# A change to a kernel

A Trainium2 kernel in raw Bass. Each change is traced through the code before it is run; then its result is given, and at the end why.

## The inputs

From the reference program:

~~~python
D_MODEL = 1024
BATCH = 1
SEQ = 256
DEPTH = 2
GRID_W = 64
CTX_LEN = 256
HEAD_DIM = 64
ATT_WIDTH = D_MODEL // 2
ML_WIDTH = D_MODEL // 4
POOL_WIDTH = D_MODEL - ATT_WIDTH - ML_WIDTH
MIX_WIDTH = ATT_WIDTH + ML_WIDTH + POOL_WIDTH
ATT_HEADS = ATT_WIDTH // HEAD_DIM
ATT_KV_HEADS = ATT_HEADS // 4
KV_WIDTH = ATT_KV_HEADS * HEAD_DIM
ML_HEADS = ML_WIDTH // HEAD_DIM
POOL_WINDOWS = (2, 4, 8, 16)
POOL_GROUPS = len(POOL_WINDOWS)
POOL_GROUP_DIM = POOL_WIDTH // POOL_GROUPS
N_GATES = 4 * ML_HEADS
IN_SPLITS = (ATT_WIDTH, KV_WIDTH, KV_WIDTH, ML_WIDTH, ML_WIDTH, ML_WIDTH, ML_WIDTH, N_GATES, POOL_WIDTH)
IN_WIDTH = sum(IN_SPLITS)
IN_OFFSETS = tuple(int(o) for o in np.cumsum(IN_SPLITS)[:-1])
D_FF = -(-8 * D_MODEL // (3 * 256)) * 256
Q_BLOCK = 128
CHUNK = 128
ROPE_THETA = 10000.0
EPS = 1e-6
F32 = jnp.float32
DEPTH_2 = 1
NORM_EPS = 1e-6
D_FF_2 = 2816
ATTN_HEAD_DIM = 64
ATTN_HEADS_PER_GROUP = 4
ATTN_GROUPS = ((128, 1), (512, 4), (2048, 16))
def setup_inputs(seed=0):
    out = dict(first_inputs(seed))
    for name, value in second_inputs(seed + 1).items():
        if name != "x":
            out[name + "_2"] = value
    return out
def setup_inputs(seed=0):
    import zlib
    import numpy as np
    out = dict(_drawn_inputs(seed))
    spreads = {}
    factors = {'q_norm': 8.0,
     'k_norm': 8.0,
     'ml_norm': 7.679,
     'gate_bias_2': 4.885,
     'rwkv_w2_2': 8.0,
     'rwkv_a0_2': 4.299,
     'rwkv_a2_2': 4.651,
     'rwkv_k_k_2': 5.367,
     'rwkv_k_a_2': 3.812,
     'rwkv_ln_w_2': 4.188,
     'rwkv_ln_b_2': 8.0,
     'ffn2_norm_2': 3.095}
    for name, (base, spread) in spreads.items():
        noise = np.random.default_rng([zlib.crc32(name.encode()), seed]).standard_normal(out[name].shape)
        drawn = base * np.exp(spread * noise) if base else spread * noise
        out[name] = jnp.asarray(drawn.astype(out[name].dtype))
    for name, factor in factors.items():
        out[name] = (out[name] * factor).astype(out[name].dtype)
    return out
~~~

## The kernel

This version passes the check below. Parts that the changes do not touch are left out, as marked.

~~~python
from contextlib import ExitStack
import numpy as np
import concourse.bass as bass
from concourse import mybir
F32 = mybir.dt.float32
F32R = mybir.dt.float32r
ALU = mybir.AluOpType
ACT = mybir.ActivationFunctionType
AX = mybir.AxisListType.X
P = 128
D = 1024
KT = D // P
T = 256
TA = 2 * T
# ... lines 15 to 28 left out
UNIT = 2048
# ... lines 30 to 32 left out
AQ, MQ, MO, MK, AK, FM_TILES = 0, 4, 6, 8, 10, 11
# ... lines 34 to 37 left out
def constant_table():
# ... lines 39 to 81 left out
    band = np.zeros((T, 4, T))
    for g, w in enumerate(POOL_WINDOWS):
        lo, hi = np.maximum(t - w // 2, 0), np.minimum(t + w // 2, T)
        s = t[:, None]
        band[:, g] = ((s >= lo) & (s < hi)) / (hi - lo).astype(f32)[None] - (s == t[None])
# ... lines 87 to 95 stand in the diff
    s, t = i[:, None] % CHUNK, np.arange(CHUNK)[None]
    c["gram"] = np.concatenate([s <= t, s < t, s <= t, s < t], 1) * 1.0
    c["eye64"] = (s == t) * 1.0
    lev, levT = [], []
    for l in range(LEVELS):
        b = 1 << l
        low = (s // (2 * b) == t // (2 * b)) & (s % (2 * b) >= b) & (t % (2 * b) < b)
        lev.append(low)
# ... lines 104 to 111 left out
    at, out = 0, {}
# ... lines 113 to 116 left out
CONSTS = constant_table()
COMMON = ("ident", "ones", "blockones", "fold")
BLOCK1 = ("rot1", "cos1", "sin1", "tri0", "tri1", "band", "sel")
BLOCK2 = tuple(k for k in CONSTS if k not in COMMON + BLOCK1)
CONST_AT, COMMON_N = column_map([(k, CONSTS[k].shape[1]) for k in COMMON])
# ... lines 122 to 141 left out
for _l in range(DEPTH):
# ... lines 143 to 153 left out
FM_ORDER = [(MK, True), (MQ, False), (AQ, False), (AQ + 2, False), (AK, True), (MO, False)]
FILL_FROM = 2
# ... lines 156 to 158 left out
    for i, (tile, full) in list(enumerate(FM_ORDER))[FILL_FROM:]:
# ... lines 160 to 180 left out
UNITS, FIRST_OF_KIND = [], {}
# ... lines 182 to 194 left out
for _i in range(ADA_FIRST):
    load_next("ada0", _i)
for _l in range(DEPTH):
    load_all(f"tma{_l}")
    for _i in range(FILL_FROM):
        load_next(f"fm{_l}", _i)
    for _n in range(-1, STEPS):
        for _x, (_p, _i) in enumerate(FILL_UNITS):
# ... lines 203 to 209 left out
        for _i in range(_f):
# ... lines 211 to 214 left out
        for _i in range(len(COLUMNS[f"down{_l}_{_x}"])):
# ... lines 216 to 220 left out
for _n, _, _ in PHASES[[n for n, _, _ in PHASES].index("up2_0"):]:
# ... lines 222 to 224 left out
RAW_UNITS = [u for u, x in enumerate(UNITS) if x[3] == "raw"]
GROUPS, FIRST_GROUP = [], {}
def groups(name, n, banks, act, dve, at=None):
    FIRST_GROUP[name] = len(GROUPS)
    for x in range(n):
        bank = (GROUPS[-1][0] + GROUPS[-1][1]) % 4 if GROUPS else 0
        bank += -bank % banks
        GROUPS.append((bank % 4 if at is None else at[x % len(at)], banks, act, dve))
def ffn_groups(r):
    n = TA if r == 0 else T
    for x, f in enumerate(FFN_PARTS[r]):
        groups(f"up{r}_{x}", f, 2 * n // 512, 1, 1)
        groups(f"down{r}_{x}", KT, 1, 0, 1)
FILL_BANKS = (5, 6)
for _l in range(DEPTH):
# ... lines 240 to 246 stand in the diff
ffn_groups(2)
for _i in range(6):
    groups(f"qk_{_i}", 1, 1, 1 - _i % 2, _i % 2)
FIRST_GROUP["qk"] = FIRST_GROUP["qk_0"]
groups("v", 2, 2, 1, 1)
groups("rkv", 14, 1, 1, 1, (0, 1))
groups("attn_up", 4, 1, 0, 1)
groups("rwkv_out", 4, 1, 0, 1)
groups("w_o", KT, 1, 0, 1)
ffn_groups(3)
ACT_EMPTIED = np.cumsum([g[2] for g in GROUPS]).tolist()
DVE_EMPTIED = np.cumsum([g[3] for g in GROUPS]).tolist()
BEFORE = [max([x for x in range(g) if GROUPS[x][0] < GROUPS[g][0] + GROUPS[g][1] and GROUPS[g][0] < GROUPS[x][0] + GROUPS[x][1]],
              default=None) for g in range(len(GROUPS))]
# ... lines 261 to 266 left out
for _u in SPLIT_UNITS:
    _n, _i = UNITS[_u][:2]
# ... lines 269 to 280 left out
    elif _n[:2] == "fm":
        _l = int(_n[2])
        _end = max(fill_group(_l, x) for x, p in enumerate(FILL[_l]) if p[:2] == ("fm", _i))
    elif _n[:3] == "tmb":
        _l = int(_n[3])
# ... lines 286 to 295 left out
for _s, _u in enumerate(SPLIT_UNITS):
    _n, _i = UNITS[_u][:2]
# ... lines 298 to 311 left out
class Chain:
    def __init__(self, eng, sem):
        self.eng, self.sem, self.n = eng, sem, 0
    def __call__(self, ins):
        ins.then_inc(self.sem, 1)
        self.n += 1
        self.eng.wait_ge(self.sem, self.n)
def build(nc, dram, out):
    ctx = ExitStack()
    with ctx:
        def sb(name, *shape):
            return ctx.enter_context(nc.sbuf_tensor(name, [P, *shape], F32))
        def sem(name):
# ... lines 325 to 330 stand in the diff
        scl = [sb(f"scl{x}", 2, KT, 2) for x in range(DEPTH)]
        eps_col = sb("eps_col", 4)
        late_gain, late_root = sb("late_gain", KT), sb("late_root", KT)
        AREA = 37888
        W_N = W_SLOTS * 2 * UNIT
        FIXED = AREA - 3 * TA - TA - 2 * TA
        PROJ, TM_AT = W_N, W_N + FM_TILES * TA
        H_IN = TM_AT + 4 * TM
        FREE = H_IN + 2 * KT * TA
# ... lines 340 to 346 left out
        assert FREE + 8096 <= AREA - 2 * TA and HIDDEN + 2 * FT * T <= FIXED and FREE2 + 3072 + 1824 <= FIXED
        def over(name, at, shape, dtype=F32R):
            with ExitStack() as room:
                if at:
                    room.enter_context(nc.sbuf_tensor(f"below_{name}", [P, at], F32))
                return room.enter_context(nc.sbuf_tensor(name, [P, *shape], dtype))
# ... lines 353 to 358 stand in the diff
        hidden_both = over("hidden_both", HIDDEN, [max(FFN_PARTS[0]), 2, TA])
        hidden_lat = over("hidden_lat", HIDDEN, [FT, 2, T])
        h_mix = over("h_mix", H_MIX, [KT, 2, T])
        attn = over("attn", ATTN, [2, 2, T])
        y_out = over("y_out", H_MIX, [KT, 2, T])
        merged = over("merged", FREE2, [KT, 2, T])
        work = sb("work", AREA)
        ps = ctx.enter_context(nc.psum_tensor("ps", [P, 8, 512], F32))
        def K(name):
            at, n = CONST_AT[name]
            return const[:, at:at + n]
        def C(name, j=0, n=1, rows=slice(0, P)):
            at, _ = PAR_AT[name]
            return par[rows, at + j:at + j + n]
# ... lines 373 to 383 left out
        proj = work[:, PROJ:TM_AT].rearrange("p (m t) -> p m t", t=TA)
        tm = work[:, TM_AT:H_IN].rearrange("p (k c) -> p k c", c=TM)
        par_in, const_in, first_in, x_in, second_in, lora2_in = (sem(f"{x}_in") for x in ("par", "const", "first", "x", "second", "lora2"))
        loaded = [sem(f"loaded{j}") for j in range(RING)]
        raw_done, unit_done = sem("raw_done"), sem("unit_done")
        w_high, w_low = sem("w_high"), sem("w_low")
        group_done, act_emptied, dve_emptied = sem("group_done"), sem("act_emptied"), sem("dve_emptied")
        chains = {e: sem(f"{e}_chain") for e in ("act", "dve", "pool")}
        stored = sem("stored")
# ... lines 393 to 406 left out
        def raw_unit(eng, x):
            u = RAW_UNITS[x]
            eng.wait_ge(loaded[u % RING], 16 * (u // RING + 1))
            return ring[:, u % RING, :]
        split_upto = {"act": 0, "dve": 0}
        def act_split(act, upto):
            while split_upto["act"] < min(upto, len(SPLIT_UNITS)):
# ... lines 414 to 417 left out
                if HAD[s] is not None:
                    kind, count = RELEASE[HAD[s]]
                    act.wait_ge(group_done if kind == "group" else unit_done, count)
                act.activation(slots[SLOT[s]][:, 0, 0:cols], ring[:, u % RING, 0:cols], ACT.Copy).then_inc(w_high, 1)
                split_upto["act"] += 1
        def dve_split(dve, upto):
            while split_upto["dve"] < min(upto, len(SPLIT_UNITS)):
# ... lines 425 to 428 left out
                dve.tensor_tensor(slots[SLOT[s]][:, 1, 0:cols], ring[:, u % RING, 0:cols], slots[SLOT[s]][:, 0, 0:cols],
                                  ALU.subtract).then_inc(w_low, 1)
# ... lines 431 to 448 left out
        def pe_residual(pe, phase, h, c0, n, kt, norm=None, order=None):
            s0, g0 = FIRST_OF_KIND[phase], FIRST_GROUP[phase]
            order = order or list(range(kt))
            for m in range(KT):
                bank = pe_group(pe, g0 + m)
                for x, k in enumerate(order):
# ... lines 455 to 459 left out
                    if x == kt - 1:
                        mm.then_inc(group_done, 1)
# ... lines 462 to 465 left out
        def dve_residual(dve, phase, c0, n, gates, norm=None):
            s0, g0 = FIRST_OF_KIND[phase], FIRST_GROUP[phase]
            kt = FFN_PARTS[int(phase[4])][int(phase[6])] if phase[:4] == "down" else KT
            for m in range(KT):
                dve_split(dve, s0 + ((m + 1) * kt - 1) // TPU + 1 + AHEAD)
                bank = GROUPS[g0 + m][0]
                dve.wait_ge(group_done, g0 + m + 1)
# ... lines 473 to 485 left out
        def act_residual(act, phase, c0, n, norm=None):
            s0, g0 = FIRST_OF_KIND[phase], FIRST_GROUP[phase]
            kt = FFN_PARTS[int(phase[4])][int(phase[6])] if phase[:4] == "down" else KT
            for m in range(KT):
                act_split(act, s0 + ((m + 1) * kt - 1) // TPU + 1 + AHEAD)
                if norm is not None:
# ... lines 492 to 495 left out
                    if norm in LATE:
                        act.activation(h_lat[:, m, 0, :], xT[:, m, T:TA], ACT.Copy, scale=gain_of(norm, m)).then_inc(h_high, 1)
        norm_sq, norm_add, norm_sum, norm_rt, norm_x = (sem(f"norm_{x}") for x in ("sq", "add", "sum", "rt", "x"))
        h_high, h_low = sem("h_high"), sem("h_low")
        x_ready = sem("x_ready")
# ... lines 501 to 524 left out
        def pe_square_sum(pe, m):
            pe.wait_ge(norm_sq, m + 1)
            pe.matmul(ps[:, 5, :], K("ones"), square[:, square_at(0, m), :], start=(m == 0), stop=(m == KT - 1)).then_inc(norm_sum, 1)
        def pe_square_sums(pe, r):
# ... lines 529 to 532 left out
            pe.matmul(ps[:, 5, 0:n], K("ones"), square[:, square_at(r, KT - 1), 0:n], start=False, stop=True).then_inc(norm_sum, 1)
# ... lines 534 to 545 left out
        def dve_norm(dve, r, dst, scale, low=None, before=None):
# ... lines 547 to 552 left out
            def low_part(m):
                h, shift = low
                for x, (lo, hi) in enumerate(norm_pieces(r)):
                    dve.wait_ge(h_high, H_DONE[r] + m * per + x + 1)
                    src, high, o = dst(m, lo, hi), h[:, m, 0, lo:hi], h[:, m, 1, lo:hi]
# ... lines 558 to 589 left out
        def dve_late_low(dve, norm, m):
            dve.wait_ge(h_high, H_DONE[LATE[norm]] + m + 1)
            dve.scalar_tensor_tensor(out=h_lat[:, m, 1, :], in0=xT[:, m, T:TA], scalar=gain_of(norm, m), in1=h_lat[:, m, 0, :],
                                     op0=ALU.mult, op1=ALU.subtract).then_inc(h_low, 1)
        late_v, late_rt, up_scaled = sem("late_v"), sem("late_rt"), sem("up_scaled")
# ... lines 595 to 629 left out
        h_gated = sem("h_gated")
        def hidden_done(r, x, f):
            return sum(FT for y in range(r)) + sum(FFN_PARTS[r][:x]) + f
        def pe_ffn(pe, r, norm, next_norm):
            hidden, h, n, c0 = ffn_operands(r)
            for x, f in enumerate(FFN_PARTS[r]):
                up = f"up{r}_{x}"
                for i in range(f):
# ... lines 638 to 648 left out
                    mm.then_inc(group_done, 1)
# ... lines 650 to 664 left out
        def act_ffn(act, r, next_norm):
            _, _, n, c0 = ffn_operands(r)
            for x, f in enumerate(FFN_PARTS[r]):
                up = f"up{r}_{x}"
                for i in range(f):
                    g = FIRST_GROUP[up] + i
                    act_split(act, FIRST_OF_KIND[up] + i + 1 + AHEAD)
                    act.wait_ge(group_done, g + 1)
# ... lines 673 to 686 left out
        def dve_ffn(dve, r, gates, next_norm):
            hidden, _, n, c0 = ffn_operands(r)
            for x, f in enumerate(FFN_PARTS[r]):
                up = f"up{r}_{x}"
                for i in range(f):
# ... lines 692 to 694 left out
                    if x and i == 0:
                        dve.wait_ge(group_done, g + 1)
                    if r >= 2:
                        if i == 0:
                            dve_late_root(dve, {2: 4, 3: 7}[r])
                        dve.wait_ge(group_done, g + 1)
# ... lines 701 to 707 left out
                    dve.tensor_tensor(hidden[:, i, 1, :], t, hidden[:, i, 0, :], ALU.subtract).then_inc(h_gated, 1)
# ... lines 709 to 711 left out
        cond_ready, ada_rows, ada_cols = (sem(f"ada_{x}") for x in ("cond", "rows", "cols"))
# ... lines 713 to 720 left out
            mm.then_inc(raw_done, 1)
        def ada_row(x):
            return (stage_buf if x < ADA_UNITS else square)[:, x % 2, 0:ADA_COLS]
# ... lines 724 to 730 stand in the diff
            act.activation(ada_row(x), ps[:, bank, 0:ADA_COLS], ACT.Copy).then_inc(ada_rows, 1)
        def pe_ada(pe):
            pe.wait_ge(cond_ready, 2)
# ... lines 734 to 771 left out
        p_in = [sem(f"p_in{b}") for b in range(2)]
        p_acc, p_taken = sem("p_acc"), sem("p_taken")
# ... lines 774 to 819 left out
        def unit_tokens(layer, full):
            return (0, TA) if full or layer < DEPTH - 1 else (T, T)
        def fm_out(layer, i, m):
            _, n = unit_tokens(layer, FM_ORDER[i][1])
            bank = GROUPS[FIRST_GROUP[f"fm{layer}_{i}"]][0]
            return ps[:, bank + m, 0:n] if n == TA else ps[:, bank, m * n:(m + 1) * n]
        def pe_project(pe, layer):
# ... lines 827 to 839 left out
            mm.then_inc(group_done, 1)
            for i, (tile, full) in enumerate(FM_ORDER[:FILL_FROM]):
                c0, n = unit_tokens(layer, full)
                s = FIRST_OF_KIND[f"fm{layer}"] + i
                pe_group(pe, FIRST_GROUP[f"fm{layer}_{i}"])
                pe_weights(pe, s)
                for m in range(2):
                    for k in range(KT):
                        mm = weight_tile(pe, fm_out(layer, i, m), s, (m * KT + k) * P, P, h_in[:, k, 0, c0:c0 + n],
# ... lines 849 to 851 left out
                mm.then_inc(group_done, 1)
            if layer == DEPTH - 1:
                pe.wait_ge(ml_abs, layer + 1)
                for x in range(EARLY[1] - 1):
                    pe_fill(pe, layer, x)
            pe_gate_columns(pe, layer)
# ... lines 858 to 863 stand in the diff
            eng.wait_ge(group_done, g + 1)
            bank = GROUPS[g][0] + 2 * me
            half = tm[:, 2 * me:2 * me + 2, :]
            copy(half[:, :, MG:AV], ps[:, bank:bank + 2, MG - 4:AV - 4])
            for tt in range(2):
                ins = copy(half[:, tt, MV:MG].rearrange("p (h c) -> p h c", h=4)[:, :, 0:HD],
                           ps[:, bank + tt, 0:4 * HD].rearrange("p (h c) -> p h c", h=4))
            ins.then_inc(mine, 1)
            split(eng, s0 + 2 + (me == 0))
            gate_rows(eng, layer)
# ... lines 874 to 887 stand in the diff
            return FIRST_OF_KIND[f"fm{layer}"] + FILL_FROM + sum(fill_split_step(layer, x) <= step for x in range(len(FILL_UNITS)))
        def pe_fill(pe, layer, x):
            phase, i, m, k0, k1, at, done = FILL[layer][x]
            s, g = FIRST_OF_KIND[f"{phase}{layer}"] + i, fill_group(layer, x)
            bank = GROUPS[g][0]
# ... lines 893 to 895 left out
            for k in range(k0, k1):
                if phase == "fm":
                    c0, n = unit_tokens(layer, FM_ORDER[i][1])
                    mm = weight_tile(pe, ps[:, bank, at:at + n], s, (m * KT + k) * P, P, h_in[:, k, 0, c0:c0 + n],
                                     h_in[:, k, 1, c0:c0 + n], k == 0, k == KT - 1)
                else:
                    tok = slice(m * P, (m + 1) * P)
                    mm = token_tile(pe, ps[:, bank, 0:TMB], s, k % (KT // 2) * TMB, TMB, h_in[:, k, 0, tok], h_in[:, k, 1, tok],
                                    k == 0, k == KT - 1)
            if done:
                mm.then_inc(group_done, 1)
# ... lines 907 to 910 left out
        def act_fill_pieces(act, layer, pieces):
            for x in pieces:
# ... lines 913 to 916 left out
                act.wait_ge(group_done, g + 1)
# ... lines 918 to 931 left out
        qk_ss, qk_rot, qk_r, qk_rt, qk_kb, qk_bc, qk_k = (sem(f"qk_{x}") for x in ("ss", "rot", "r", "rt", "kb", "bc", "k"))
# ... lines 933 to 955 left out
        def pe_qk_tile(pe, layer, step):
# ... lines 957 to 962 left out
            pe.matmul(ps[:, 4, 0:T], rot_gain[x // 4], proj[:, tile, T:TA], start=True, stop=True).then_inc(qk_rot, 1)
# ... lines 964 to 1006 left out
        def dve_keys(dve, layer):
            dve.wait_ge(qk_bc, layer + 1)
            dve.wait_ge(qk_r, 5 * layer + 5)
            dve.tensor_tensor(proj[:, AK, :], proj[:, AK, :], ps[:, 4, :], ALU.mult).then_inc(qk_k, 1)
        at_s, at_max, at_exp, at_p, at_t, at_pt, at_o, at_high, at_out = (
            sem(f"at_{x}") for x in ("scores", "max", "exp", "probs", "turned", "probsT", "o", "high", "out"))
# ... lines 1013 to 1018 left out
        def pe_attention(pe, layer):
# ... lines 1020 to 1023 left out
            for i in range(n + 2):
                if i == 1:
                    pe.wait_ge(pl_low, layer + 1)
                if i < n:
                    if i >= 2:
                        pe.wait_ge(at_exp, base + 2 * i - 2)
                    for x in (2 * i, 2 * i + 1):
                        qt, j, b, nk = units[x]
                        pe.matmul(ps[:, score_bank(x), 0:nk], proj[64 * b:64 * b + 64, AQ + j, qt * P:(qt + 1) * P],
                                  proj[64 * b:64 * b + 64, AK, 0:nk], start=True, stop=True).then_inc(at_s, 1)
# ... lines 1034 to 1059 left out
        def act_attention(act, layer):
            units, base = attention_units(layer), AT_BASE[layer]
            n = len(units)
            for i in range(n + 5):
# ... lines 1064 to 1074 left out
                if 2 <= i < n + 2:
# ... lines 1076 to 1080 left out
                    act.activation(probsT[x % 4][:, 0:nk], ps[:, 6 + x % 2, 0:nk], ACT.Copy).then_inc(at_pt, 1)
                if i >= 5 and units[i - 5][2] == 1:
# ... lines 1083 to 1085 left out
                    act.activation(mix[:, j, 0, qt * P:(qt + 1) * P], ps[:, (x // 2) % 2, 0:P], ACT.Copy).then_inc(at_high, 1)
        def dve_attention(dve, layer):
            units, base = attention_units(layer), AT_BASE[layer]
            n = len(units)
            for i in range(n + 6):
# ... lines 1091 to 1108 left out
                if i >= 6 and units[i - 6][2] == 1:
# ... lines 1110 to 1112 left out
                    dve.tensor_tensor(mix[:, j, 1, qt * P:(qt + 1) * P], ps[:, (x // 2) % 2, 0:P],
                                      mix[:, j, 0, qt * P:(qt + 1) * P], ALU.subtract).then_inc(at_out, 1)
        pl_mean, pl_in, pl_y, pl_high, pl_low = (sem(f"pl_{x}") for x in ("mean", "in", "y", "high", "low"))
# ... lines 1116 to 1149 left out
        def dve_pool_mix(dve, layer):
            c0, n = unit_tokens(layer, False)
            dve.wait_ge(pl_high, layer + 1)
            for g in range(2):
                ins = dve.scalar_tensor_tensor(out=mix[:, 6 + g, 1, c0:c0 + n], in0=ps[:, 5 + g, 0:n],
                                               scalar=C(f"pool_scale{layer}", g), in1=mix[:, 6 + g, 0, c0:c0 + n],
                                               op0=ALU.mult, op1=ALU.subtract)
            ins.then_inc(pl_low, 1)
        ml_t, ml_abs, ml_ln, ml_rows, ml_cols, ml_enm = (
            sem(f"ml_{x}") for x in ("gates_t", "abs", "ln", "rows", "cols", "enm"))
        ml_nb, ml_nbs, ml_s, ml_z, ml_e, ml_ez, ml_p, ml_num, ml_h = (
            sem(f"ml_{x}") for x in ("nb", "nb_sb", "s", "z", "e", "masked", "p", "num", "h"))
        ml_sq, ml_hn, ml_hT = (sem(f"ml_{x}") for x in ("sq", "hn", "hT"))
        ml_cols_taken = sem("ml_cols_taken")
        ma = Area(2 * 2 * UNIT, W_N)
        pbuf = ma(8 * TA).rearrange("p (s d t) -> p s d t", s=4, d=2)
        hsum = pbuf[:, 0].rearrange("p d (t h v) -> p (d t) h v", h=4, v=64)
        vones = tm[:, :, MV:MG].rearrange("p t (h c) -> p t h c", h=4)
        ma = Area(FREE, AREA - 2 * TA)
# ... lines 1169 to 1175 stand in the diff
        qk_sq, qk_scale = ma(TA), ma(40).rearrange("p (m t b) -> p m t b", t=4, b=2)
        rot_gain = [ma(P) for _ in range(2)]
        gated, pooled = nb[:, 0], nb[:, 1]
        probs = [ebuf[:, b, d] for b in range(2) for d in range(2)]
        probsT = [hnum[:, d].rearrange("p t h v -> p (t h v)")[:, b * TA:(b + 1) * TA] for d in range(2) for b in range(2)]
        at_small = proj[:, MK + 1, 0:4 * 64].rearrange("p (k n) -> p k n", k=4)
        key_rows = proj[:, MQ].rearrange("p (r d) -> p r d", d=HD)
# ... lines 1183 to 1202 left out
        def pe_gate_columns(pe, layer):
            pe.wait_ge(ml_rows, layer + 1)
            for k, row in enumerate((ml_pre[:, 0:4:2, :], ml_b)):
                for d in range(2):
                    for tt in range(4):
                        mm = pe.transpose(ps[:, 4, 4 * ((k * 2 + d) * 4 + tt):4 * ((k * 2 + d) * 4 + tt) + 4],
                                          row[:, d, tt * P:(tt + 1) * P], K("ident")[0:4, 0:4])
            mm.then_inc(ml_cols, 1)
        def pe_mlstm(pe, layer):
            c0, _ = unit_tokens(layer, False)
            def running_max(h, d):
                n = 2 * (4 * layer + h) + d
                if h >= 2:
                    pe.wait_ge(qk_r, 5 * layer + 2 * (h - 1))
                if h or d:
# ... lines 1218 to 1224 stand in the diff
                pe.wait_ge(ml_p, 4 * hh + 4)
                if h >= 1:
                    pe.wait_ge(ml_h, hh)
# ... lines 1228 to 1236 left out
            pe.wait_ge(first_in, 16)
# ... lines 1238 to 1240 left out
            for h in range(4):
                hh = 4 * layer + h
                b = 64 * (h % 2)
                for s in range(4):
# ... lines 1245 to 1252 stand in the diff
                    if layer == 0 and step:
                        pe_ada_fold(pe, ADA_FIRST + step - 1)
                    pe_qk_sums_of(pe, layer, step)
# ... lines 1256 to 1269 left out
        def pe_readout(pe, layer):
            pe.wait_ge(ml_hn, layer + 1)
            for tt in ml_tiles(layer):
                for f in range(2):
                    mm = pe.transpose(ps[:, f, tt * P:(tt + 1) * P],
# ... lines 1275 to 1280 stand in the diff
        def act_mlstm(act, layer):
            c0, n = unit_tokens(layer, False)
# ... lines 1283 to 1287 left out
            def take_running_max(h, d):
# ... lines 1289 to 1292 left out
                act.activation(nb[:, h % 2, d, :], ps[:, 4, 0:TA], ACT.Copy).then_inc(ml_nbs, 1)
# ... lines 1294 to 1296 left out
            for h in range(4):
                for s in range(4):
                    for d in range(2):
                        lo, hi = ml_range(s, d, c0)
# ... lines 1301 to 1306 stand in the diff
                    if s in (1, 2) and h < 3:
                        take_running_max(h + 1, s - 1)
                    if step >= 1:
                        act_fill(act, layer, step - 1)
                    act_split(act, fill_upto(layer, step))
            act.wait_ge(act_emptied, ACT_EMPTIED[max(fill_group(layer, x) for x, p in enumerate(FILL[layer])
                                                     if p[0] == "fm" and FM_ORDER[p[1]][0] == MO)])
            act.activation(proj[:, MO:MO + 2, c0:TA], proj[:, MO:MO + 2, c0:TA], ACT.Sigmoid).then_inc(ml_sig, 1)
# ... lines 1315 to 1327 left out
        def act_readout_high(act, layer):
            c0, _ = unit_tokens(layer, False)
            act.wait_ge(ml_mixed, layer + 1)
            act.activation(mix[:, 4:6, 0, c0:TA], gated[:, :, c0:TA], ACT.Copy).then_inc(ml_high, 1)
        ml_hsum, ml_sig, ml_ss, ml_rt, ml_mixed, ml_high = (sem(f"ml_{x}") for x in ("hsum", "sig", "ss", "rt", "mixed", "high"))
        def pool_mlstm(pool, layer):
            c0, _ = unit_tokens(layer, False)
            for h in range(4):
                for s in range(4):
                    for d in range(2):
# ... lines 1338 to 1340 left out
                        if lo <= s * P < hi:
                            diag = ebuf[:, s % 2, d, s * P:(s + 1) * P]
                            pool.tensor_tensor(diag, diag, K(f"tri{d}"), ALU.mult).then_inc(ml_ez, 1)
# ... lines 1344 to 1349 stand in the diff
            link(ins)
            lf, li = ml_pre[:, 1:4:2, :], ml_pre[:, 0:4:2, :]
            dve.scalar_tensor_tensor(out=ml_e1, in0=lf, scalar=-1.0, in1=lf, op0=ALU.mult, op1=ALU.max).then_inc(ml_abs, 1)
            dve_split(dve, FIRST_OF_KIND[f"fm{layer}"] + FILL_FROM + 1)
            dve.wait_ge(ml_ln, layer + 1)
            link(dve.scalar_tensor_tensor(out=lf, in0=lf, scalar=0.0, in1=ml_e1, op0=ALU.min, op1=ALU.subtract))
            z = ml_zero
            B, Dr, M = ml_b, li, ml_max
            def scans(dst, a, b, op):
                dve.tensor_tensor_scan(dst[:, 0, :], a[:, 0, :], b[:, 0, :], 0.0, op, op)
                link(dve.tensor_tensor_scan(dst[:, 1, 0:T][:, ::-1], a[:, 1, 0:T][:, ::-1], b[:, 1, 0:T][:, ::-1], 0.0, op, op))
                link(dve.tensor_tensor_scan(dst[:, 1, T:TA][:, ::-1], a[:, 1, T:TA][:, ::-1], b[:, 1, T:TA][:, ::-1],
                                            dst[:, 1, 0:1], op, op))
# ... lines 1363 to 1370 stand in the diff
            dve.tensor_copy(cols[:, 0].rearrange("p d t h -> p (d t h)"), ps[:, 4, 0:32]).then_inc(ml_cols_taken, 1)
            dve.wait_ge(ml_cols_taken, layer + 1)
            t0 = ml_tiles(layer)[0]
            dve.wait_ge(first_in, 16)
# ... lines 1375 to 1396 left out
            copy = lambda o, i: dve.tensor_copy(o, i)
# ... lines 1398 to 1402 left out
            for n in range(16):
# ... lines 1404 to 1407 left out
                dve.wait_ge(ml_s, m + 1)
                if s == 0 and h >= 1:
                    dve.wait_ge(ml_num, hh)
                for d in range(2):
                    lo, hi = ml_range(s, d, c0)
                    dve.wait_ge(ml_e, 2 * m + d + 1)
                    if lo <= s * P < hi:
                        ez += 1
                        dve.wait_ge(ml_ez, ez)
# ... lines 1417 to 1422 stand in the diff
                dve.wait_ge(ml_p, m + 1)
                if s == 1 and h >= 1:
                    outputs(h - 1)
# ... lines 1426 to 1480 left out
        def two_tiles(pe, phase, i, h, norm=None, late=None):
# ... lines 1482 to 1493 left out
            mm.then_inc(group_done, 1)
        sr_rot, sr_cos, sr_out = (sem(f"sr_{x}") for x in ("rot", "cos", "out"))
        two = lambda v: v.rearrange("p (m t) -> p m t", t=T)
        def pe_qkv(pe):
# ... lines 1498 to 1503 left out
            for c in range(2):
# ... lines 1505 to 1517 left out
                mm.then_inc(group_done, 1)
                if c == 0:
                    pe_rope(pe, 5)
        def qk_emptied(eng, i):
            g = FIRST_GROUP["qk"] + i
            if GROUPS[g][2]:
                eng.wait_ge(act_emptied, ACT_EMPTIED[g])
            else:
                eng.wait_ge(dve_emptied, DVE_EMPTIED[g])
# ... lines 1527 to 1532 left out
        def pool_rope(pool):
            for i in range(6):
# ... lines 1535 to 1537 left out
                pool.tensor_tensor(two(s_cos[i % 2]), qkT[:, 2 * i:2 * i + 2, :],
                                   K("cos2").unsqueeze(1).broadcast_to([P, 2, T]), ALU.mult).then_inc(sr_cos, 1)
# ... lines 1540 to 1545 left out
        def evacuate_qkv(eng, copy, mine, split, me, rope=None):
            for i in range(6):
                g = FIRST_GROUP["qk"] + i
                split(eng, FIRST_OF_KIND["qk"] + i + 1 + AHEAD)
                if GROUPS[g][2 + me]:
                    eng.wait_ge(group_done, g + 1)
                    copy(qkT[:, 2 * i:2 * i + 2, :], ps[:, GROUPS[g][0], :].rearrange("p (m t) -> p m t", t=T)).then_inc(mine, 1)
                if rope and i == 2:
                    eng.wait_ge(second_in, 16)
                if rope and i >= 2:
                    rope(eng, i - 2)
            for c in range(2):
# ... lines 1558 to 1561 left out
                eng.wait_ge(group_done, g + 1)
                copy(vtm[:, me, c * 384:(c + 1) * 384], ps[:, GROUPS[g][0] + me, 0:384]).then_inc(mine, 1)
# ... lines 1564 to 1579 left out
        def act_rkv(act, i):
            g = FIRST_GROUP["rkv"] + i
            n = min(2, R_TILES - RKV_ORDER[i])
            act.wait_ge(group_done, g + 1)
# ... lines 1584 to 1592 left out
        lora_ready = sem("lora_ready")
        S_UNITS = [(qt, hh) for qt in range(2) for hh in range(4)]
        s_max = sem("s_max")
# ... lines 1596 to 1655 left out
        def dve_dilated(dve, step):
            if step < len(S_UNITS):
# ... lines 1658 to 1661 left out
                dve.tensor_tensor(s_masked[:, 0:w], s_scores(w), K(f"see{S_UNITS[step][0]}"), ALU.add).then_inc(s_max, 1)
# ... lines 1663 to 1672 left out
        def dve_dilated_out(dve):
            dve.wait_ge(at_o, SB + len(S_UNITS))
            high, low = (attn[:, :, x, :].rearrange("p m (q t) -> p q m t", q=2) for x in range(2))
            o = ps[:, 3, :].rearrange("p (q m t) -> p q m t", q=2, m=2)
            link(dve.tensor_copy(high, o))
            dve.tensor_tensor(low, o, high, ALU.subtract).then_inc(attn_done, 1)
        attn_done = sem("attn_done")
# ... lines 1680 to 1740 left out
        (rw_kk, rw_ss, rw_mx, rw_rt, rw_lora, rw_sig, rw_ka, rw_log, rw_exp, rw_rk, rw_bon, rw_ops, rw_bonus) = (
            sem(f"rw_{x}") for x in ("kk", "ss", "mx", "rt", "lora", "sig", "ka", "log", "exp", "rk", "bon", "ops", "bonus"))
        (rw_tr, rw_taken, rw_gram, rw_gm, rw_aab, rw_T0, rw_X, rw_P, rw_Pc, rw_U, rw_T, rw_f, rw_fc, rw_z, rw_zc) = (
            sem(f"rw_{x}") for x in ("turned", "taken", "gram", "masked", "aab", "t_0", "x", "p", "p_sb", "tp", "t", "f",
                                     "f_sb", "z", "z_sb"))
        (rs_u, rs_U, rs_s, rs_st, rs_y, gn_y, gn_c, gn_sq, gn_ss, gn_rt, gn_n, gn_gate, gn_t, gn_out, gn_high, gn_done) = (
            sem(f"rs_{x}") for x in ("u", "u_sb", "s", "state", "y", "y_sb", "centred", "sq", "ss", "rt", "normed", "gate",
                                     "turned", "out", "high", "done"))
        gate_taken = sem("gate_taken")
# ... lines 1750 to 1782 left out
        def pe_lengths(pe, g):
# ... lines 1784 to 1787 left out
            pe.matmul(ps[:, 2, :], K("blockones"), flat(e_rn), start=True, stop=True).then_inc(rw_ss, 1)
        def pe_lora(pe, g, x):
# ... lines 1790 to 1793 left out
            rows = slice(64 * x, 64 * x + 64)
# ... lines 1795 to 1798 left out
        def pe_bonus(pe, g):
            pe.wait_ge(rw_rk, g + 1)
            pe.wait_ge(rw_sig, 2 * g + 2)
            pe.matmul(ps[:, 2, :], K("blockones"), flat(e_rn), start=True, stop=True).then_inc(rw_bon, 1)
        def pe_turn(pe, g):
# ... lines 1804 to 1814 left out
            for tt in range(2):
                if tt:
                    pe.wait_ge(rw_taken, 4 * g + 3)
                for q in range(4 * tt, 4 * tt + 4):
# ... lines 1819 to 1821 left out
                    for p in range(2):
                        c = 2 * tt + p
                        rows = slice(64 * p, 64 * p + 64)
# ... lines 1825 to 1840 left out
        def pe_level_p(pe, g, l):
# ... lines 1842 to 1844 left out
            for half in range(2):
# ... lines 1846 to 1848 left out
                for q in range(4 * half, 4 * half + 4):
                    for p in range(2):
                        rows = slice(64 * p, 64 * p + 64)
# ... lines 1852 to 1854 left out
        def pe_level_u(pe, g, l):
            if l == 0:
                pe.wait_ge(rw_taken, 4 * g + 4)
            for half in range(2):
                n = (g * (LEVELS - 1) + l) * 2 + half
                pe.wait_ge(rw_Pc, n + 1)
                for q in range(4 * half, 4 * half + 4):
                    o = (q % 4) * 128
                    for p in range(2):
                        rows = slice(64 * p, 64 * p + 64)
# ... lines 1865 to 1870 left out
        def pe_values(pe, g):
            if g:
                pe.wait_ge(gn_out, g)
            for q in range(8):
                for p in range(2):
                    rows = slice(64 * p, 64 * p + 64)
# ... lines 1877 to 1879 left out
        def pe_solved(pe, g):
            pe.wait_ge(rw_T, (g + 1) * (LEVELS - 1) * 2)
            for q in range(8):
                tt, j, hb = unit_of(q)
                for p in range(2):
                    rows = slice(64 * p, 64 * p + 64)
# ... lines 1886 to 1889 left out
            for q in range(8):
                for p in range(2):
                    rows = slice(64 * p, 64 * p + 64)
# ... lines 1893 to 1895 left out
        def pe_scan_step(pe, g, c):
            tt, p = c // 2, c % 2
            rows = slice(64 * p, 64 * p + 64)
# ... lines 1899 to 2010 left out
        def act_turned(act, g):
            for x, (bank, dst) in enumerate(((4, g_at), (5, g_bh), (2, g_v), (7, g_kh))):
                act.wait_ge(rw_tr, 4 * g + x + 1)
                act.activation(dst, ps[:, bank, :].rearrange("p (q d) -> p q d", d=HD), ACT.Copy).then_inc(rw_taken, 1)
        def act_level(act, g, l):
            for half in range(2):
                n = (g * (LEVELS - 1) + l) * 2 + half
                act.wait_ge(rw_P, n + 1)
                act.activation(g_P[:, 4 * half:4 * half + 4, :], by_unit(ps[:, 4 + half, 0:256], 4), ACT.Copy).then_inc(rw_Pc, 1)
        def act_values(act, g):
            act.wait_ge(rw_f, g + 1)
            act.activation(g_F, by_unit(ps[:, 0, :], 8), ACT.Copy).then_inc(rw_fc, 1)
# ... lines 2023 to 2034 left out
        def act_output(act, g):
            act.wait_ge(gn_out, g + 1)
            act.activation(y_out[:, 2 * g:2 * g + 2, 0, :], y_now, ACT.Copy).then_inc(gn_high, 1)
# ... lines 2038 to 2091 left out
        def dve_logs(dve, g):
# ... lines 2093 to 2095 left out
            dve.tensor_tensor(chunks(e_le), chunks(e_ls)[:, :, CHUNK - 1:CHUNK].broadcast_to([P, 8, CHUNK]), chunks(e_ls),
                              ALU.subtract).then_inc(rw_log, 1)
# ... lines 2098 to 2124 left out
        def dve_masks(dve, g):
# ... lines 2126 to 2140 left out
            dve.tensor_tensor(g_T[:, :, 1, :], g_T[:, :, 1, :], all8(K("eye64")), ALU.add).then_inc(rw_T0, 1)
# ... lines 2142 to 2162 left out
        def dve_scan_values(dve, g, c):
            tt, p = c // 2, c % 2
            rows = slice(64 * p, 64 * p + 64)
# ... lines 2166 to 2198 left out
        def dve_output_low(dve, g):
            high, low = (y_out[:, 2 * g:2 * g + 2, x, :] for x in range(2))
            dve.wait_ge(gn_high, g + 1)
            dve.tensor_tensor(low, y_now, high, ALU.subtract).then_inc(gn_done, 1)
# ... lines 2203 to 2279 left out
        mg_sum, mg_high, mg_low = (sem(f"mg_{x}") for x in ("sum", "high", "low"))
# ... lines 2281 to 2470 left out
    return np.concatenate([tiles(x, w.shape[1]) for x in (w[:D // 2], w[D // 2:])], 0)
def layout(i):
# ... lines 2473 to 2475 left out
    for l in range(DEPTH):
# ... lines 2477 to 2481 left out
        fm = tiles(np.concatenate([mk, mq, aq, ak, np.zeros_like(ak), mo], 1), P)
# ... lines 2483 to 2506 left out
    def put(name, v, rows=slice(0, P)):
        at, n = PAR_AT[name]
# ... lines 2509 to 2547 left out
~~~

## The check

Each version is built for the chip and then run in the instruction-level simulator with its race detector on. The run must end, and the outputs must be finite and agree with the reference within bounds. A version can fail by a data race, a semaphore race, a deadlock, NaN or inf, wrong values, a read of memory that it has not written, or a refusal by the build. The simulator fills memory that was never written with NaN and refuses most reads of bytes that still belong to an earlier tile.

## Change 1, to the kernel above

~~~diff
--- before.py
+++ after.py
@@ -87,9 +87,9 @@
     c["band"] = band.reshape(2, P, 4, T).transpose(1, 0, 2, 3).reshape(P, -1)
     sel = np.zeros((P, 4, P))
     for h in range(4):
-        sel[h, h] = 1
+        sel[h, h] = sel[32 + h, h] = 1
     c["sel"] = sel.reshape(P, -1)
-    fold = np.zeros((P, 2))
+    fold = np.zeros((P, 8))
     for j in range(4):
         fold[32 * j, 0] = fold[32 * j + 1, 1] = 1
     c["fold"] = fold
@@ -240,7 +240,7 @@
     groups(f"tma{_l}", 1, 4, 1, 1)
     for _i, (_tile, _full) in enumerate(FM_ORDER[:FILL_FROM]):
         _banks = 2 * (TA if _full else tokens_of(_l)) // 512
-        groups(f"fm{_l}_{_i}", 1, _banks, int(_banks == 2), 1)
+        groups(f"fm{_l}_{_i}", 1, _banks, 1, 1)
     groups(f"fill{_l}", sum(p[-1] for p in FILL[_l]), 1, 1, 0, FILL_BANKS)
     groups(f"out{_l}", KT, 1, 0, 1)
     ffn_groups(_l)
@@ -325,6 +325,9 @@
             return ctx.enter_context(nc.semaphore(name))
         xT = sb("xT", KT, TA)
         ring = sb("ring", RING, UNIT)
+        with ExitStack() as room:
+            room.enter_context(nc.sbuf_tensor("below_sel", [P, CONST_AT["sel"][0]], F32))
+            sel = room.enter_context(nc.sbuf_tensor("sel", [P, 4, P], F32R))
         const = sb("const", CONST_N)
         par = sb("par", PAR_N)
         mod = [sb(f"mod{x}", 48, 2) for x in range(DEPTH)]
@@ -353,6 +356,9 @@
         REST = FREE2 + 3 * D
         slots = [over(f"W{x}", x * 2 * UNIT if x < W_SLOTS else REST, [2, UNIT]) for x in range(W_SLOTS + 1)]
         h_in = over("h_in", H_IN, [KT, 2, TA])
+        proj_part = over("proj_part", PROJ, [FM_TILES, TA])
+        ml_part = over("ml_part", 2 * 2 * UNIT + 4 * TA, [2, 2, TA])
+        ml_neg = over("ml_neg", FREE + 12 * TA, [2, TA])
         mix = over("mix", H_IN, [KT, 2, TA])
         h_both = over("h_both", H_FFN, [KT, 2, TA])
         h_lat = over("h_lat", H_FFN, [KT, 2, T])
@@ -724,7 +730,7 @@
         def ada_fold(pe, x, i):
             for m in range(2):
                 at = ADA_FOLD + 4 * i + 2 * m
-                mm = pe.matmul(ps[:, 7, at:at + 2], ada_row(x)[:, m * P:(m + 1) * P], K("fold"), start=True, stop=True)
+                mm = pe.matmul(ps[:, 7, at:at + 2], ada_row(x)[:, m * P:(m + 1) * P], K("fold")[:, 0:2], start=True, stop=True)
             return mm
         def take_ada(act, x, bank):
             act.wait_ge(raw_done, x + 1)
@@ -858,6 +864,22 @@
             last = FIRST_GROUP[f"fill{layer}"] - 1
             pe.wait_ge(act_emptied, ACT_EMPTIED[last])
             pe.wait_ge(dve_emptied, DVE_EMPTIED[last])
+        mq_high, mq_low = sem("mq_high"), sem("mq_low")
+        by_segment = lambda v: v.rearrange("p (s t) -> p s t", t=T)
+        def beside(tile, c0, n):
+            return ml_part[:, int(tile == MK), c0 // T:(c0 + n) // T, 0:T]
+        def act_second_heads(act, layer):
+            act.wait_ge(ml_s, 16 * layer + 8)
+            for tile, full in FM_ORDER[:FILL_FROM]:
+                c0, n = unit_tokens(layer, full)
+                act.activation(beside(tile, c0, n), by_segment(proj[:, tile + 1, c0:c0 + n]), ACT.Copy).then_inc(mq_high, 1)
+        def dve_second_heads(dve, layer):
+            for i, (tile, full) in enumerate(FM_ORDER[:FILL_FROM]):
+                c0, n = unit_tokens(layer, full)
+                dve.wait_ge(mq_high, 4 * layer + 2 + i + 1)
+                ins = dve.tensor_tensor(by_segment(proj_part[:, tile + 1, c0:c0 + n]), by_segment(proj[:, tile + 1, c0:c0 + n]),
+                                        beside(tile, c0, n), ALU.subtract)
+            ins.then_inc(mq_low, 1)
         def evacuate_project(eng, copy, mine, split, layer, me, gate_rows):
             s0, g = FIRST_OF_KIND[f"fm{layer}"], FIRST_GROUP[f"tma{layer}"]
             split(eng, s0 + 1)
@@ -874,14 +896,14 @@
             for i, (tile, full) in enumerate(FM_ORDER[:FILL_FROM]):
                 c0, n = unit_tokens(layer, full)
                 g = FIRST_GROUP[f"fm{layer}_{i}"]
-                if GROUPS[g][1] == 2:
+                high = proj_part[:, tile, c0:c0 + n]
+                if me == 0:
                     eng.wait_ge(group_done, g + 1)
-                    copy(proj[:, tile + me, c0:c0 + n], fm_out(layer, i, me)).then_inc(mine, 1)
-                elif GROUPS[g][2 + me]:
-                    eng.wait_ge(group_done, g + 1)
-                    for m in range(2):
-                        ins = copy(proj[:, tile + m, c0:c0 + n], fm_out(layer, i, m))
-                    ins.then_inc(mine, 1)
+                    eng.activation(high, fm_out(layer, i, 0), ACT.Copy).then_inc(mq_high, 1)
+                    copy(proj[:, tile + 1, c0:c0 + n], fm_out(layer, i, 1)).then_inc(mine, 1)
+                else:
+                    eng.wait_ge(mq_high, 4 * layer + i + 1)
+                    eng.tensor_tensor(beside(tile, c0, n), by_segment(fm_out(layer, i, 0)), by_segment(high), ALU.subtract).then_inc(mine, 1)
             if me == 0:
                 split(eng, s0 + 4)
         def fill_upto(layer, step):
@@ -1169,7 +1191,7 @@
         nb = ma(2 * 2 * TA).rearrange("p (b d t) -> p b d t", b=2, d=2)
         ebuf = ma(4 * TA).rearrange("p (b d t) -> p b d t", b=2, d=2)
         hnum = ma(4 * TA).rearrange("p (d t h v) -> p d t h v", d=2, h=4, v=64)
-        ml_neg = ma(2 * TA)[0:4].rearrange("p (d t) -> p d t", d=2)
+        ma(2 * TA)
         cols = ma(64).rearrange("p (k d t h) -> p k d t h", k=2, d=2, t=4)
         hden = ma(3 * 2 * 4).rearrange("p (k d t) -> p k d t", k=3, d=2)
         hss = ma(2 * 16).rearrange("p (k n) -> p k n", k=2)
@@ -1218,7 +1240,7 @@
                     pe.wait_ge(ml_nbs, n)
                 else:
                     pe.wait_ge(ml_cols_taken, layer + 1)
-                pe.matmul(ps[:, 4, 0:TA], K("sel")[0:4, h * P:(h + 1) * P], ml_neg[:, d, :], start=True, stop=True)\
+                pe.matmul(ps[:, 4, 0:TA], sel[0:36, h, :], ml_neg[0:36, d, :], start=True, stop=True)\
                     .then_inc(ml_nb, 1)
             def sums(h):
                 hh = 4 * layer + h
@@ -1245,8 +1267,15 @@
                     n = 4 * hh + s
                     if n >= 2 + 16 * layer:
                         pe.wait_ge(ml_p, n - 1)
-                    pe.matmul(ps[:, n % 2, c0:TA], proj[b:b + 64, MK + h // 2, s * P:(s + 1) * P],
-                              proj[b:b + 64, MQ + h // 2, c0:TA], start=True, stop=True).then_inc(ml_s, 1)
+                    if (h, s) == (2, 0):
+                        pe.wait_ge(mq_low, layer + 1)
+                    o, rows = by_segment(ps[:, n % 2, c0:TA]), slice(b, b + 64)
+                    k = [proj_part[rows, MK + h // 2, s * P:(s + 1) * P], beside(MK, s // 2 * T, T)[rows, 0, s % 2 * P:(s % 2 + 1) * P]]
+                    q = [by_segment(proj_part[rows, MQ + h // 2, c0:TA]), beside(MQ, c0, TA - c0)[rows]]
+                    high, low = (0, 1) if h < 2 else (1, 0)
+                    pe.matmul(o, k[high], q[high], start=True, stop=False)
+                    pe.matmul(o, k[high], q[low], start=False, stop=False)
+                    pe.matmul(o, k[low], q[high], start=False, stop=True).then_inc(ml_s, 1)
                     if s in (1, 2) and h < 3:
                         running_max(h + 1, s - 1)
                     step = 4 * h + s
@@ -1275,6 +1304,9 @@
                                       hsum[:, tt, 2 * f:2 * f + 2, :].rearrange("p h v -> p (h v)"), K("ident"))
             mm.then_inc(ml_hT, 1)
         def act_gate_rows(act, layer):
+            if layer == 0:
+                act.wait_ge(first_in, 16)
+                act.activation(sel[0:36], K("sel")[0:36].rearrange("p (h c) -> p h c", h=4), ACT.Copy)
             act.wait_ge(ml_abs, layer + 1)
             alink(act.activation(ml_e1, ml_e1, ACT.Exp, scale=-1.0))
             act.activation(ml_e1, ml_e1, ACT.Ln, bias=1.0).then_inc(ml_ln, 1)
@@ -1301,6 +1333,8 @@
                         m = 8 * (4 * layer + h) + 2 * s + d
                         act.wait_ge(ml_z, m + 1)
                         act.activation(ebuf[:, s % 2, d, lo:hi], ebuf[:, s % 2, d, lo:hi], ACT.Exp).then_inc(ml_e, 1)
+                    if (h, s) == (2, 0):
+                        act_second_heads(act, layer)
                     step = 4 * h + s
                     if layer == 0 and step >= 1:
                         take_ada(act, ADA_FIRST + step - 1, 7)
@@ -1344,6 +1378,7 @@
         def dve_gate_rows(dve, layer):
             dve.memset(vones[:, :, :, 64:65], 1.0)
             dve.memset(ml_zero, 0.0)
+            dve.memset(ml_neg[0:32].bitcast(F32), 0.0)
             dve.wait_ge(ml_t, layer + 1)
             for ty in range(4):
                 ins = dve.tensor_scalar(ml_pre[:, ty, :], ps[0:4, 4 + ty, :], C(f"b_gates{layer}", ty, 1, slice(0, 4)), None, ALU.add)
@@ -1363,8 +1398,10 @@
             scans(B, lf, z.unsqueeze(1).broadcast_to([4, 2, TA]), ALU.add)
             link(dve.tensor_tensor(Dr, li, B, ALU.subtract))
             scans(M, Dr, Dr, ALU.max)
-            dve.tensor_scalar(ml_neg, M, -1.0, None, ALU.mult)
+            dve.tensor_scalar(ml_neg[0:4], M, -1.0, None, ALU.mult)
             dve.tensor_tensor(B, B, M, ALU.add).then_inc(ml_rows, 1)
+            dve.wait_ge(ml_rows, layer + 1)
+            dve.scalar_tensor_tensor(out=ml_neg[32:36], in0=M, scalar=-1.0, in1=ml_neg[0:4], op0=ALU.mult, op1=ALU.subtract)
         def dve_mlstm(dve, layer):
             c0, _ = unit_tokens(layer, False)
             dve.wait_ge(ml_enm, layer + 1)
@@ -1417,6 +1454,8 @@
                     ins = dve.scalar_tensor_tensor(out=pbuf[:, s, d, lo:hi], in0=ps[:, m % 2, lo:hi], scalar=0.125,
                                                    in1=ebuf[:, s % 2, d, lo:hi], op0=ALU.mult, op1=ALU.mult)
                 ins.then_inc(ml_p, 1)
+                if n == 7:
+                    dve_second_heads(dve, layer)
                 if n in QK_STEPS:
                     dve_qk_tile(dve, layer, n)
                 dve_split(dve, fill_upto(layer, n))
~~~

### Trace

1. Hunks in order.
- `sel` constant: ones added at rows 32+h. `fold` widened from 2 to 8 columns.
- `groups(f"fm{_l}_{_i}", 1, _banks, 1, 1)`: ACT now always counts as an emptier.
- `sel` F32R tensor laid over `const`'s "sel" columns.
- F32R views: `proj_part` over `proj`; `ml_part` at 2*2*UNIT+4*TA; `ml_neg` at FREE+12*TA.
- `K("fold")[:, 0:2]`.
- New semaphores `mq_high`, `mq_low`; helpers `beside`, `act_second_heads`, `dve_second_heads`.
- `evacuate_project`: ACT rounds tile 0 and copies tile 1; DVE subtracts tile 0.
- `ml_neg` area becomes a bare `ma(2 * TA)`; running max uses K=36; scores become three F32R matmuls.
- ACT rounds `sel`; ACT and DVE call the second-head routines; DVE memsets `ml_neg[0:32]` and writes rows 32:36.

2. Does `sel` land on the right bytes, and who writes them? `below_sel` takes `CONST_AT["sel"][0]` columns, the room closes, and `const` starts at the same base, so `sel[:, h, :]` is `K("sel")[:, h*P:(h+1)*P]`. The DMA writes it, and ACT waits `first_in` 16 and rewrites rows 0:36 in place as F32R. PE reads those rows after `ml_cols_taken`. DVE posts that after `ml_ln`, which a later ACT instruction in strict FIFO posts. Ones at rows h and 32+h fit the two-term sum. `fold` keeps its two used columns.

3. Is `ml_neg` at the old place, fully written? nb, ebuf and hnum take 4*TA each, so the next piece starts at FREE+12*TA, which matches. The area total is 7168+64+24+32+512+40+256 = 8096, equal to the assert. Rows 0:32 get zero, rows 0:4 then -M, and rows 32:36 get -M minus the rounded value. The residual reads rows 0:4 after `dve.wait_ge(ml_rows, layer + 1)`, posted by a later DVE instruction. Both SBUF inputs start in quadrant 0. PE comes after `ml_cols_taken`, a still later DVE instruction. All 36 rows are written. The memset goes through an F32 bitcast; whether the builder minds is not printed.

4. Does `ml_part` collide with `pbuf`? `pbuf` starts at 8192 with 1024 columns per s; `ml_part` starts at 10240, so it is s=2 for MQ and s=3 for MK, columns 0:T of each d. For s=2,3 the forward range begins at s*P >= 256. For d=1, `scans` runs 0:T backwards and then T:TA backwards seeded from `dst[:, 1, 0:1]`, so a source in T:TA reaches only T:TA. The halves below T should therefore stay unused; `ml_range` itself is left out.

5. Does it collide with weight slot 2? `slots[2]` covers 8192 to 12288, and its low half is exactly `ml_part`. DVE now writes `beside(MK)` once `mq_high` reaches 4*layer+1, when only fm group 0 is known done; PE may still be reading unit fm1. If fm1 sits in slot 2 this is a race. The `SLOT` assignment is left out, so this stays open and carries only some weight.

6. Counts of `mq_high`. Layer 0: evacuation posts 1 and 2, second heads 3 and 4. DVE waits 1, 2, then 3, 4. Layer 1 gives 5 to 8 the same way. Each fm group gets one ACT and one DVE `mine` increment, agreeing with the new `1, 1`. PE's wait on `ACT_EMPTIED[last]` and `DVE_EMPTIED[last]` covers `high`, `beside` and `proj[tile+1]` before the first score.

7. Can the second-head hand-over hang? ACT at (2,0) waits `ml_z` for step 8, then `ml_s` 16*layer+8. PE posts score 7 after `ml_p` for step 5, so it is not held by `mq_low`. DVE posts `ml_p` for n=7, then waits `mq_high` 4*layer+3. PE at n=8 waits `mq_low`. The order is score 7, ACT high, DVE low, score 8: no cycle in the printed lines. By `ml_s` 8, all first-head scores have read `beside`, so the overwrite is safe. For h>=2 `(high, low) = (1, 0)` matches `beside` high and `proj_part` low.

8. Score operands: k slices are [64,128]; q is [64, segments, 256], with c0=256 giving one segment. Output `ps[:, n % 2, c0:TA]` stays in one bank; start and stop form one group. `high*high + high*low + low*high` keeps accuracy close to fp32.

9. PSUM banks in the new evacuation. Layer 0: n=512, `_banks`=2, so `fm_out(0, i, 0)` is bank b and `fm_out(0, i, 1)` is bank b+1. ACT's second copy and DVE's subtraction touch different banks.
Layer 1, i=0 (MK, full): two banks, the same.
Layer 1, i=1 (MQ, not full): `unit_tokens` gives (256, 256), so `_banks` = 2*256//512 = 1. `fm_out` then returns `ps[:, bank, 0:256]` for m=0 and `ps[:, bank, 256:512]` for m=1, one bank.

10. What orders the two engines there? ACT issues `eng.activation(high, fm_out(layer, i, 0), ACT.Copy).then_inc(mq_high, 1)` and directly after it `copy(proj[:, tile + 1, c0:c0 + n], fm_out(layer, i, 1))`. DVE waits `mq_high` 4+1+1=6, posted by the first of these, then reads `fm_out(layer, 1, 0)`. Nothing puts DVE's read after ACT's second copy, nor the reverse. Both span 128 partitions of one bank. The Trainium skill's PSUM page says ScalarE and VectorE on one bank and quadrant at once collide, read against read and disjoint columns included. The removed `elif GROUPS[g][2 + me]` branch, with `int(_banks == 2)`, gave this group to DVE alone, so the old code had no such pair.

11. Could timing hide it? DVE may arrive late from its gate scans, and ACT's copy of 256 columns is short. No semaphore enforces that, so an ordering-based checker would find the pair unordered. Whether the simulator's detector flags two reads is not printed.

12. Weighing: counts and numerics close on printed lines, views and hand-over only as far as those lines go. The fault that stands is the unordered ACT and DVE access to the single MQ bank in layer 1; the slot 2 overlap, if real, is a race met earlier. Both belong to the same class. The forecast is a race or PSUM bank conflict, with some chance that the reads are tolerated and the version passes.

Verdict before the run: it fails with a data race (chance of passing: 35 in 100).

### Result

The version failed with a data race.

~~~text
PsumBankConflict: PSUM bank conflict (core 0): DVE READ(ps) and the earlier Activation READ(ps) both use PSUM bank 2, partitions 0-31, and nothing orders them: the earlier instruction is Activation instruction #354 and engine DVE is only synchronized with Activation instructions through #353.
Prior Instruction I-14467 : ACT Activation out=[dt.float32@work_set+15104:[[37888, 128], [1, 256]]] in=[dt.float32@ps_set+1280:[[4096, 128], [1, 256]], 0, 1, 0] func=ActivationFunctionType.Copy  update:S[act_emptied]++1
Current Instruction I-17090 : DVE TensorTensor wait:S[mq_high]>=6 out=[dt.float32r@ml_part_set+512:[[2048, 128], [1, 256]]] in=[dt.float32@ps_set+1024:[[4096, 128], [1, 256]], dt.float32r@proj_part_set+2304:[[5632, 128], [1, 256]]] op=AluOpType.subtract  update:S[dve_emptied]++1
~~~

## Trying a fix

Steps 9 and 10 found this: DVE's `mq_high` >= 6 reaches only Activation #353, while #354 copies from bank 2 at +1280 and DVE reads +1024. Waiting for #354's own `act_emptied` count supplies the order; moving `mq_high` would disturb other counts. No other printed place repeats it.

~~~diff
--- before.py
+++ after.py
@@ -904,4 +904,5 @@
                 else:
                     eng.wait_ge(mq_high, 4 * layer + i + 1)
+                    eng.wait_ge(act_emptied, ACT_EMPTIED[g])
                     eng.tensor_tensor(beside(tile, c0, n), by_segment(fm_out(layer, i, 0)), by_segment(high), ALU.subtract).then_inc(mine, 1)
             if me == 0:
~~~

`ACT_EMPTIED[g]` counts the `act_emptied` increment of the second ACT copy, now one for every fm group, so DVE reads the bank only after it. The ACT copy waits for nothing that DVE posts later, so no cycle appears. Layer 0 and the layer 1 MK group got past this point. What remains open is layer 1 after it, its second heads, and the final values; a pass is likely. Chance of passing: 83 in 100.

The patched version passed the check.

The run confirms the added order; the patched version was not run on a chip. The patch cures the fault but adds more order than needed: three of the four fm groups use two banks, and there DVE is ordered after an ACT copy from another bank. "moving `mq_high` would disturb other counts" is false: with ACT's two copies exchanged, ACT's last read of the group would raise `mq_high`, and `mq_high` and `act_emptied` would each still rise once per group.

## Why change 1 failed

Two engines may not use one PSUM bank and quadrant together, reads included: the rule is from the Trainium skill's PSUM page, and the check enforces it. Before the change, `int(_banks == 2)` and the removed `elif` branch left a one-bank group to DVE alone.

A chip would be harmed if the two reads overlapped: the page measured `PSUM_COLLISION` and wrong data for ScalarE and VectorE reads of one bank.

The trace in hindsight. Steps 9 and 10 decided the case, and they hold.

Step 11 left open whether two reads are flagged; the message settles that they are. Step 3's doubt about the F32 bitcast is settled for the build, since the patched version keeps that line.

Steps 4 and 5 rested on the left-out `ml_range` and `SLOT`. The patched version adds no wait for unit fm1 before DVE writes `beside(MK)`, and the check reported nothing there.

To carry over. When two engines share the work on a PSUM tile, check the trips where their parts fall in one bank and quadrant, and check that the second engine's wait covers the first engine's last access there, not only an earlier one.
